# A change to a kernel

A Trainium2 kernel in raw Bass. Each change is traced through the code before it is run; then its result is given, and at the end why.

## The inputs

From the reference program:

~~~python
D_MODEL = 1024
BATCH = 1
SEQ = 256
DEPTH = 2
DEC_BATCH = 8
DEC_SEQ = 1
PAST_LEN = 1024
PAGE_SIZE = 128
BRANCH_W = D_MODEL // 2
HEAD_DIM = 64
ROPE_THETA = 500000.0
EPS = 1e-6
NEG = -1e30
FORCE = 1e9
Q_BLOCK = 128
HG_HEADS = 4
HG_K = BRANCH_W // HG_HEADS
HG_V = BRANCH_W // HG_HEADS
HG_CHUNK = 64
DSA_HEADS = BRANCH_W // HEAD_DIM
DSA_KV_HEADS = 2
IDX_HEADS = 8
IDX_DIM = 64
DSA_TOPK = 256
NSA_HEADS = BRANCH_W // HEAD_DIM
NSA_KV_HEADS = 2
CMP_BLOCK = 32
CMP_STRIDE = 16
CMP_HIDDEN = HEAD_DIM
SEL_BLOCK = 64
SEL_TOPN = 16
WINDOW = 512
DSA_KV_W = DSA_KV_HEADS * HEAD_DIM
NSA_KV_W = NSA_KV_HEADS * HEAD_DIM
IN_SPLITS = (
    HG_HEADS * HG_K, HG_HEADS * HG_K, HG_HEADS * HG_V, BRANCH_W,
    DSA_HEADS * HEAD_DIM, DSA_KV_W, DSA_KV_W, IDX_HEADS * IDX_DIM, IDX_DIM, IDX_HEADS, BRANCH_W,
    NSA_HEADS * HEAD_DIM, NSA_KV_W, NSA_KV_W, NSA_KV_W, NSA_KV_W, NSA_KV_W, NSA_KV_W, NSA_HEADS * 3, BRANCH_W,
    D_MODEL, D_MODEL, D_MODEL,
)
def setup_inputs(seed: int = 0) -> dict:
    key = jax.random.key(seed)
    ks = jax.random.split(key, 20)
    nrm = lambda k, shape, scale: scale * jax.random.normal(k, shape, jnp.float32)
    n_pages = PAST_LEN // PAGE_SIZE
    n_used = DEC_BATCH * n_pages
    n_phys = n_used + (n_used + 3) // 4
    page_table = jax.random.permutation(ks[2], n_phys)[:n_used].reshape(DEC_BATCH, n_pages).astype(jnp.int32)
    wc = min(WINDOW, PAST_LEN)
    return {
        'x_prompt': nrm(ks[0], (BATCH, SEQ, D_MODEL), 1.0),
        'x_sample': nrm(ks[1], (DEC_BATCH, DEC_SEQ, D_MODEL), 1.0),
        'cache_kv': nrm(ks[3], (DEPTH, n_phys, PAGE_SIZE, CACHE_W), 1.0),
        'page_table': page_table,
        'state_win': nrm(ks[4], (DEPTH, DEC_BATCH, wc, WIN_W), 1.0),
        'state_hgrn': nrm(ks[5], (DEPTH, DEC_BATCH, HG_HEADS, HG_K, HG_V), 0.3),
        'norm_g': 1.0 + nrm(ks[6], (DEPTH, D_MODEL), 0.02),
        'w_in': nrm(ks[7], (DEPTH, D_MODEL, IN_COLS), D_MODEL ** -0.5),
        'hgrn_lb_logits': nrm(ks[8], (DEPTH, HG_HEADS * HG_K), 0.5),
        'hgrn_onorm_g': 1.0 + nrm(ks[9], (DEPTH, HG_HEADS * HG_V), 0.02),
        'dsa_qk_norm_g': 1.0 + nrm(ks[10], (DEPTH, 2, HEAD_DIM), 0.02),
        'dsa_idx_k_norm_g': 1.0 + nrm(ks[11], (DEPTH, IDX_DIM), 0.02),
        'nsa_qk_norm_g': 1.0 + nrm(ks[12], (DEPTH, 4, HEAD_DIM), 0.02),
        'nsa_cmp_pe': nrm(ks[13], (DEPTH, 2, CMP_BLOCK, HEAD_DIM), 0.1),
        'nsa_cmp_w1': nrm(ks[14], (DEPTH, 2, CMP_BLOCK * HEAD_DIM, CMP_HIDDEN), (CMP_BLOCK * HEAD_DIM) ** -0.5),
        'nsa_cmp_b1': nrm(ks[15], (DEPTH, 2, CMP_HIDDEN), 0.01),
        'nsa_cmp_w2': nrm(ks[16], (DEPTH, 2, CMP_HIDDEN, HEAD_DIM), CMP_HIDDEN ** -0.5),
        'w_branch': nrm(ks[17], (DEPTH, 3, BRANCH_W, D_MODEL), BRANCH_W ** -0.5),
        'w_out': nrm(ks[18], (DEPTH, D_MODEL, D_MODEL), D_MODEL ** -0.5),
    }
def setup_inputs(seed=0):
    import zlib
    import numpy as np
    out = dict(_drawn_inputs(seed))
    spreads = {}
    factors = {'hgrn_onorm_g': 5.776,
     'dsa_qk_norm_g': 7.088,
     'dsa_idx_k_norm_g': 6.094,
     'nsa_qk_norm_g': 4.405,
     'nsa_cmp_pe': 5.228,
     'nsa_cmp_b1': 43.758}
    for name, (base, spread) in spreads.items():
        noise = np.random.default_rng([zlib.crc32(name.encode()), seed]).standard_normal(out[name].shape)
        drawn = base * np.exp(spread * noise) if base else spread * noise
        out[name] = jnp.asarray(drawn.astype(out[name].dtype))
    for name, factor in factors.items():
        out[name] = (out[name] * factor).astype(out[name].dtype)
    return out
~~~

## The kernel

This version passes the check below. Parts that the changes do not touch are left out, as marked.

~~~python
import numpy as np
import concourse.bass as bass
from concourse import mybir
from contextlib import ExitStack
F32 = mybir.dt.float32
I32 = mybir.dt.int32
ALU = mybir.AluOpType
ACT = mybir.ActivationFunctionType
AXX = mybir.AxisListType.X
D = 1024
LP = 256
NS = 8
LT = LP + NS
# ... lines 14 to 20 left out
KD = D // 128
# ... lines 22 to 32 left out
ROWS = NS * NH
# ... lines 34 to 41 left out
Z_IQ, Z_DQ, Z_NQ, Z_IK, Z_DK, Z_NCK, Z_NSK, Z_NWK, Z_NCV, Z_IW, Z_NBG, Z_HF, Z_HQ = (
# ... lines 43 to 106 left out
LAST_IN_SLOT = {SLOT_AT[_n][0]: _n for _n in STREAM}
CONST = {}
# ... lines 109 to 115 stand in the diff
NCONST = _off
NFIRST = 4 * 128
def constants():
    c = {n: np.zeros((128, w), np.float32) for n, (_, w) in CONST.items()}
    p = np.arange(128)
    c["ident"][:] = np.eye(128)
    c["head_ones"][:] = (p[:, None] // HD == p[None, :] // HD) / HD
    c["ones"][:] = 1
# ... lines 124 to 128 left out
    pos = np.concatenate([np.arange(LP), np.full(NS, PAST)]).astype(np.float32)
    inv = np.float32(500000.0) ** (-np.arange(half, dtype=np.float32) / half)
    ang = (pos[None, :] * inv[:, None]).astype(np.float32).astype(np.float64)
    c["cos"][:] = 1
    for b in (0, HD):
        for r in (0, half):
            c["cos"][b + r:b + r + half] = np.cos(ang)
            c["sin"][b + r:b + r + half] = np.sin(ang)
# ... lines 137 to 142 left out
    q, k = p[:, None], np.arange(LP)[None, :]
    c["causal"][:, :128] = np.where(k[:, :128] <= q, 0, NEG)
    c["causal"][:, 128:] = np.where(k <= q + 128, 0, NEG)
    end = np.arange(NCP) * CS + CB - 1
    for i in range(2):
        ok = end[None, :] <= q + 128 * i
        c["cmp_add"][:, i * NCP:(i + 1) * NCP] = np.where(ok, 0, NEG)
# ... lines 150 to 155 stand in the diff
                               - np.maximum(cs[:, None], ss[None, :]), 0, None) / CB
    c["group_sum"][:] = p[:, None] % ROWS // 4 == np.arange(ROWS)[None, :] // 4
    forced = np.isin(np.arange(NSEL), (0, NSEL - 2, NSEL - 1))
    c["not_forced"][:] = ~forced
    c["forced"][:] = forced * FORCE
    c["order"][:] = np.arange(NSEL) + 1
    return np.concatenate([c[n] for n in CONST], axis=1)
def branch_gate_rows():
    m = np.zeros((24, 3, 4, 128), np.float32)
# ... lines 165 to 168 left out
def hybrid_step(nc, x_prompt, x_sample, cache_kv, page_table, state_win, state_hgrn, norm_g, w_in,
# ... lines 170 to 173 left out
    with ctx:
# ... lines 175 to 181 left out
        hT = sb("hT", [128, KD, LT])
# ... lines 183 to 206 left out
        pt = sb("pt", [1, NS * NPG], I32)
        st = sb("st", [128, 64])
# ... lines 209 to 215 stand in the diff
            assert off + n <= ARENA, (off, shape)
            v = arena[0:rows, off:off + n]
            if len(shape) == 2:
                v = v.rearrange("p (a b) -> p a b", a=shape[0])
            if len(shape) == 3:
                v = v.rearrange("p (a b c) -> p a b c", a=shape[0], b=shape[1])
            if len(shape) == 4:
                v = v.rearrange("p (a b c d) -> p a b c d", a=shape[0], b=shape[1], c=shape[2])
            return v
# ... lines 225 to 236 stand in the diff
        acc = at(12960, 384)
        msk = at(13728, 384)
# ... lines 239 to 249 left out
        S = at(14112, NS, 4, 128)
        E_ = at(18208, 4, LP)
# ... lines 252 to 254 left out
        kT = at(23360, 4, LT)
        fT = at(24416, 4, LT)
# ... lines 257 to 299 left out
        def K(name, rows=128):
            o, w = CONST[name]
            return cst[0:rows, o:o + w]
        ident, head_ones, ones, rot = K("ident"), K("head_ones"), K("ones"), K("rot")
        lvl = K("levels").rearrange("p (l t) -> p l t", l=8).bitcast(I32)
        causal = K("causal")
        ps = ctx.enter_context(nc.psum_tensor("ps", [128, 8, 512], F32))
        all_steps = []
        class Steps:
            def __init__(self, name, steps, lead=0):
                self.sem, self.steps, self.done, self.lead = sem(name), list(steps), 0, lead
                self.n = len(self.steps)
                all_steps.append(self)
            def __call__(self, r, step):
                return r * self.n + (self.steps.index(step) + 1 + self.lead * self.n)
            def before(self, r, step):
                assert self.lead
                return r * self.n + (self.steps.index(step) + 1)
            def mark(self, step):
                assert self.steps[self.done % len(self.steps)] == step, (step, self.steps, self.done)
                self.done += 1
                return 1
# ... lines 322 to 335 left out
        proj_ready, proj_free = sem("proj_ready"), sem("proj_free")
# ... lines 337 to 343 left out
        grp_p = Steps("grp_p", ["rot iq", "ss k", "rot k", "ss dq", "rot dq", "ss nq", "rot nq"])
# ... lines 345 to 353 left out
        skey_p = Steps("skey_p", sum([[f"T {u}"] + [f"dot {u - 1}"] * (u > 0) for u in range(4)], []) + ["dot 3"], lead=1)
        skey_a = Steps("skey_a", [f"T {u}" for u in range(4)])
# ... lines 356 to 363 stand in the diff
        at_a = Steps("at_a", [f"e 0{t}{g}" for t, g in GH] + sum([[f"pt {a}{t}{g}" for t, g in GH] + [f"e {a + 1}{t}{g}" for t, g in GH] * (a < 2)
                                                                 for a in range(3)], []))
# ... lines 366 to 373 left out
        pg_a = Steps("pg_a", sum([[f"K {w}"] + [f"C {w}"] * (w % NU < 4) for w in range(NW)], []))
# ... lines 375 to 386 left out
        ga_v = Steps("ga_v", [f"b {a} {d}" for a in range(3) for d in range(KD)])
        block = ctx.enter_context(nc.Block())
# ... lines 389 to 394 stand in the diff
            return (row[:, t, 128:256], row[:, t, 704:832], wrow[:, t, 128:256])[a]
        def slab_view(name):
# ... lines 397 to 461 left out
        def _(sp):
# ... lines 463 to 466 left out
            def small_loads(l):
# ... lines 468 to 475 left out
                for i, (kv, c) in enumerate(((0, 0), (0, HD), (1, 0))):
                    sp.dma_start(w2[:, i, c:c + HD], nsa_cmp_w2[l, kv]).then_inc(small_in, 16)
            sp.wait_ge(init_done, 2)
            small_loads(0)
            for l in range(DEPTH):
                l1 = bass.ds(l, 1)
                def send(name):
# ... lines 483 to 486 left out
                    if at_ >= NSLOT:
                        old = STREAM[at_ - NSLOT]
                        if old in SLAB_OF:
                            sp.wait_ge(proj_ready, l * NJOB + LAST_JOB[old])
# ... lines 491 to 516 left out
                for h in range(4):
                    sp.dma_start(S[:, :, h, :], state_hgrn[l1, :, h].rearrange("a s k v -> k (a s) v")).then_inc(S_in, 16)
                for name in GATES[3:] + STREAM[len(SLABS):len(SLABS) + 3]:
                    send(name)
                for kv in range(2):
                    for k in range(2):
                        sp.dma_start(w1[:, kv, :, k * HD:k * HD + HD],
                                     nsa_cmp_w1[l, kv].rearrange("(k t q) c -> k q t c", k=2, t=ST)[k]).then_inc(w1_in, 16)
# ... lines 525 to 550 left out
            sp.wait_ge(y_out, 80)
        @block.gpsimd
        def _(pool):
# ... lines 554 to 559 stand in the diff
            for l in range(DEPTH):
                l1 = bass.ds(l, 1)
                one = lambda ap: ap.rearrange("a t c -> (a t) c")
# ... lines 563 to 572 left out
                pool.dma_start(one(s_win[l1, :, WIN - 1, :]), wrow[0:NS, 2, :]).then_inc(rows_out, 16)
                pool.dma_start(s_win[l1, :, 0:WIN - 1, :].rearrange("a s w c -> (a s) w c"),
# ... lines 575 to 581 stand in the diff
                        for g, h in enumerate(halves):
                            nc.gpsimd.tensor_copy(XP[h2, kv, :, g * NPB:(g + 1) * NPB],
                                                  Z[h, z, 0:LP].rearrange("p (n t u) -> p t n u", t=ST, u=2)[:, :, :, u])
                        nc.gpsimd.tensor_copy(XP[h2, kv, :, 2 * NPB:], peT[h2, kv, :].rearrange("p (k t u) -> p t k u", t=ST, u=2)[:, :, :, u])
# ... lines 586 to 604 left out
        def _(pe):
# ... lines 606 to 621 left out
            for k in range(KD):
# ... lines 623 to 625 left out
                nc.tensor.transpose(ps[:, k, LP:LT], xsr[:, c], ident[0:NS, 0:NS]).then_inc(nx_p.sem, nx_p.mark(f"xT {k}"))
# ... lines 627 to 631 left out
            for l in range(DEPTH):
                def project(name, only=None):
# ... lines 634 to 637 left out
                    for j, job in enumerate(jobs):
                        if only not in (None, j):
                            continue
                        n = JOB_AT[name, j]
                        pe.wait_ge(proj_free, l * NJOB + (n + 1))
                        if is_T(job):
                            for k in range(KD):
                                if n == 0:
                                    pe.wait_ge(norm_v.sem, norm_v(l, f"hT {k}"))
                                last = mm(ps[0:job[3], n % 2, 0:LT], v[:, k, job[2]:job[2] + job[3]], hT[:, k, :], start=(k == 0), stop=(k == KD - 1))
                            last.then_inc(proj_ready, 1)
                        else:
                            o, width = job[2], job[3]
                            for t in range(2):
                                for k in range(KD):
                                    last = mm(ps[:, n % 2, t * 256:t * 256 + width], hT[:, k, t * 128:t * 128 + 128],
# ... lines 654 to 659 stand in the diff
                            last.then_inc(proj_ready, 1)
                def group(step):
# ... lines 662 to 665 left out
                    if kind == "ss":
# ... lines 667 to 671 left out
                        last.then_inc(grp_p.sem, grp_p.mark(f"ss {name}"))
# ... lines 673 to 675 left out
                    else:
                        jl = max(JOB_AT[nm, j] for nm in ("iq0", "iq1") for j in range(2))
                        pe.wait_ge(proj_free, l * NJOB + (jl + 3))
# ... lines 679 to 749 left out
                Zq = Z[:, Z_HQ:Z_HQ + 4, :]
                pe.wait_ge(hg_v.sem, hg_v(l, "f"))
# ... lines 752 to 755 left out
                last.then_inc(hg_p.sem, hg_p.mark("a diag"))
                for i in range(8):
                    pe.wait_ge(hg_v.sem, hg_v(l, f"m {i}"))
                    b = 4 if i % 2 == 0 else 2
                    m = M_[:, i % 2, :].rearrange("p (h t) -> p h t", h=4)
                    if i < 7:
                        pe.wait_ge(hg_v.sem, hg_v(l, f"a {i - 2}" if i >= 2 else "a diag"))
# ... lines 763 to 769 left out
                    last.then_inc(hg_p.sem, hg_p.mark(f"a {i}"))
                    project(*next(gates))
                project(*next(gates))
                pe.wait_ge(hg_v.sem, hg_v(l, "a 6"))
                pe.wait_ge(hg_a.sem, hg_a(l, "far"))
                pe.wait_ge(proj_free, l * NJOB + JOB_AT["hi1", 0] + 4)
                for h in range(4):
                    c = slice(h * 128, h * 128 + 128)
                    mm(ps[:, 6, c], HV[:, 0, c], AT[:, 0, h, :], start=True, stop=True)
                    mm(ps[:, 7, c], HV[:, 0, c], AT[:, 2, h, :], start=True, stop=False)
                    last = mm(ps[:, 7, c], HV[:, 1, c], AT[:, 1, h, :], start=False, stop=True)
                last.then_inc(hg_p.sem, hg_p.mark("o"))
                project(*next(gates))
                pe.wait_ge(hg_v.sem, hg_v(l, "m 8"))
                kf = M_[:, 0, :].rearrange("p (h t) -> p h t", h=4)
                for t in range(2):
                    for h in range(4):
# ... lines 787 to 793 stand in the diff
                kft = M_[:, 1, :].rearrange("p (t c) -> p t c", t=2)
                for h in range(4):
                    c = slice(h * 128, h * 128 + 128)
                    mm(ps[:, 4, c], kft[:, 0, c], HV[:, 0, c], start=True, stop=False)
# ... lines 798 to 835 stand in the diff
                        for g, r in enumerate(halves):
                            q = Z[r, zq + j, t * 128:t * 128 + 128]
                            if t == 0:
                                last = mm(ps[:, g, j * 128:j * 128 + 128], q, Z[r, zk, 0:128], start=True, stop=True)
# ... lines 840 to 847 stand in the diff
                        for g in range(2):
                            pe.wait_ge(at_v.sem, at_v(l, f"n {a}{t}{g}"))
                            x = SX[t][:, g, :].rearrange("p (j s) -> p j s", j=4)
                            for kb in range(t + 1):
                                for j in range(4):
                                    last = nc.tensor.transpose(ps[:, (g, 2 + 2 * g + kb)[t], j * 128:j * 128 + 128], x[:, j, kb * 128:kb * 128 + 128], ident)
                            last.then_inc(at_p.sem, at_p.mark(f"t {a}{t}{g}"))
                        pe.wait_ge(at_a.sem, at_a(l, f"pt {a}{t}1"))
                        if a < 2:
# ... lines 857 to 864 stand in the diff
                        last.then_inc(at_p.sem, at_p.mark(f"o {a}{t}"))
                pe.wait_ge(at_v.sem, at_v(l, "ev 21"))
                pe.wait_ge(windows, l + 1)
                pe.wait_ge(w1_in, l * 64 + 64)
                for kv in range(2):
                    for t in range(ST):
                        last = mm(ps[:, kv, 0:2 * NPB + 2], w1[:, kv, t, :], XP[:, kv, t, :], start=(t == 0), stop=(t == ST - 1))
                    last.then_inc(cp_p.sem, cp_p.mark(f"h {kv}"))
# ... lines 873 to 903 left out
                def page_scores(w):
                    s, j = w // NU, w % NU
                    pe.wait_ge(pg_a.sem, pg_a(l, f"K {w}"))
# ... lines 907 to 917 left out
                def compress(g, part):
                    kv = part // 2
# ... lines 920 to 932 left out
                for w in range(NW):
# ... lines 934 to 936 left out
                    if w >= 2:
                        pe.wait_ge(pg_a.sem, pg_a(l, f"K {w - 2}"))
# ... lines 939 to 983 left out
                nc.tensor.transpose(ps[0:NCS, 4, 0:ROWS], sc4[0:ROWS, 0:NCS], ident[0:ROWS, 0:ROWS]).then_inc(dc_p.sem, dc_p.mark("t cmp"))
                pe.wait_ge(dc_a.sem, dc_a(l, "t cmp"))
                mm(ps[halves[1], 3, 0:NSEL], PTc[0:NCS, :], K("cover", NCS), start=True, stop=True).then_inc(dc_p.sem, dc_p.mark("imp"))
# ... lines 987 to 998 left out
                nc.tensor.transpose(ps[0:NS, 4, 384:448], dr[0:ROWS, 32:32 + NS], ident[0:ROWS, 0:ROWS]).then_inc(dc_p.sem, dc_p.mark("PT"))
# ... lines 1000 to 1077 left out
        def _(act):
            A = nc.scalar.activation
            def copy(out, in_, scale=1.0):
                return A(out, in_, ACT.Copy, scale=scale)
# ... lines 1082 to 1084 left out
            act.sem_inc(proj_free, 2)
            for l in range(DEPTH):
                for k in range(KD):
                    act.wait_ge(nx_v.sem, nx_v(l, f"x {k}"))
                    A(SQX[:, k, :], xT[:, k, :], ACT.Square).then_inc(norm_a.sem, norm_a.mark(f"sq {k}"))
# ... lines 1090 to 1092 left out
                A(rstd, rstd, ACT.Exp, scale=-0.5).then_inc(norm_a.sem, norm_a.mark("rstd"))
                if l == 0:
                    act.wait_ge(lb_v, 1)
                    A(lbl[:, 0:DEPTH, :], lbl[:, 0:DEPTH, :], ACT.Exp).then_inc(lb_a, 1)
                def evacuate(name, only=None):
                    for j, job in enumerate(SLAB_OF[name][2]):
# ... lines 1099 to 1101 left out
                        act.wait_ge(proj_ready, l * NJOB + (n + 1))
                        src = ps[0:min(job[3], 128), n % 2, 0:LT]
                        if name[:2] == "hf":
                            A(fT[:, job[1] - Z_HF, :], src, ACT.Sigmoid)
                            A(kT[:, job[1] - Z_HF, :], src, ACT.Sigmoid, scale=-1.0).then_inc(proj_free, 1)
                            continue
                        if job[0] == "Y":
                            copy(Y[:, job[1] // 4, job[1] % 4, :], src).then_inc(proj_free, 1)
                            continue
                        if job[1] in SQUARES and job[0] == "T":
                            b, i, group = SQUARES[job[1]]
                            copy(Z[:, job[1], :], src)
                            A(SQ[b][:, i, :], src, ACT.Square).then_inc(proj_free, 1)
                            if job[1] == (Z_NWK if group == "k" else GROUPS[group][0] + 3):
                                act.drain().then_inc(grp_a.sem, grp_a.mark(f"sq {group}"))
                            continue
                        if job[0] == "T":
                            A(Z[0:job[3], job[1], :], src, ACT.Silu if name[:2] == "hq" else ACT.Copy).then_inc(proj_free, 1)
                            continue
                        dst = {"rows": row, "win": wrow, "hv": HV}[job[1]]
# ... lines 1122 to 1127 stand in the diff
                    act.wait_ge(grp_p.sem, grp_p(l, f"ss {name}"))
                    A(T1[:, 0:n, :], ps[:, 2:2 + n, 0:LT], ACT.Ln, bias=epsb[:, :])
                    act.drain()
                    A(T1[:, 0:n, :], T1[:, 0:n, :], ACT.Exp, scale=-0.5).then_inc(grp_a.sem, grp_a.mark(f"rs {name}"))
                for name in FRONT:
                    if name in SLAB_OF:
                        evacuate(name)
                    elif name[:2] == "ss":
# ... lines 1136 to 1149 left out
                copy(iwP, ps[:, 2, 0:2 * NH].rearrange("p (t h) -> p t h", t=2), IW_SCALE).then_inc(pidx_a.sem, pidx_a.mark("iw"))
# ... lines 1151 to 1154 left out
                for h in range(NH):
# ... lines 1156 to 1158 left out
                    A(RL[:, h % 2, :], ps[:, 4 + h % 2, 0:384], ACT.Relu).then_inc(pidx_a.sem, pidx_a.mark(f"relu {h}"))
# ... lines 1160 to 1171 left out
                act.drain().then_inc(hg_a.sem, hg_a.mark("gates"))
                evacuate("hi0")
                act.wait_ge(skey_p.sem, skey_p(l, "dot 3"))
                A(RI.rearrange("p (b c) -> p b c", b=2), ps[0:ROWS, 6:8, :], ACT.Relu).then_inc(sidx_a.sem, sidx_a.mark("relu"))
                evacuate("hi1")
                act.wait_ge(sidx_p.sem, sidx_p(l, "flat"))
                copy(work[:, 0:PAST].rearrange("p (b c) -> p b c", b=2), ps[0:NS, 2:4, :]).then_inc(sidx_a.sem, sidx_a.mark("flat"))
                gates = iter(GATE_JOBS)
                act.wait_ge(hg_v.sem, hg_v(l, "f"))
                A(D_, fT[:, :, 0:LP], ACT.Ln).then_inc(hg_a.sem, hg_a.mark("ln"))
                DE = (E_, D_)
                for i in range(9):
                    act.wait_ge(hg_v.sem, hg_v(l, f"d {i}"))
                    A(DE[i % 2], DE[i % 2], ACT.Exp).then_inc(hg_a.sem, hg_a.mark(f"e {i}"))
                    if i:
                        evacuate(*next(gates))
                act.wait_ge(hg_p.sem, hg_p(l, "a 7"))
                copy(AT[:, 2, :, :], ps[:, 6, :].rearrange("p (h t) -> p h t", h=4)).then_inc(hg_a.sem, hg_a.mark("far"))
                evacuate(*next(gates))
                act.wait_ge(hg_p.sem, hg_p(l, "o"))
                for t in range(2):
                    last = copy(HO[:, :, t * 128:t * 128 + 128], ps[:, 6 + t, :].rearrange("p (h t) -> p h t", h=4))
                last.then_inc(hg_a.sem, hg_a.mark("o"))
                evacuate(*next(gates))
# ... lines 1196 to 1202 stand in the diff
                evacuate(*next(gates))
# ... lines 1204 to 1217 stand in the diff
                    for t, g in GH:
                        act.wait_ge(at_v.sem, at_v(l, f"s {a}{t}{g}"))
                        x = SX[t][:, g, :].rearrange("p (j s) -> p j s", j=4)
                        c = 8 * t + 4 * g
                        for j in range(4):
                            A(x[:, j, :], x[:, j, :], ACT.Exp, bias=st[:, c + j:c + j + 1], accum_out=sa[:, c + j:c + j + 1])
                        act.drain().then_inc(at_a.sem, at_a.mark(f"e {a}{t}{g}"))
                exps(0)
                for a in range(3):
                    for t, g in GH:
# ... lines 1228 to 1235 left out
                        copy(PT[t][:, g, :].rearrange("p (b c) -> p b c", b=n), ps[:, b:b + n, :]).then_inc(at_a.sem, at_a.mark(f"pt {a}{t}{g}"))
                    if a < 2:
                        exps(a + 1)
                for kv in range(2):
                    act.wait_ge(cp_p.sem, cp_p(l, f"h {kv}"))
                    copy(hB[:, kv, :], ps[HD:128, kv, 0:2 * NPB + 2]).then_inc(cp_a.sem, cp_a.mark(f"hb {kv}"))
                silu_gates(slice(2, 3))
                for kv in range(2):
                    act.wait_ge(cp_v.sem, cp_v(l, f"sum {kv}"))
                    A(hidP[:, kv, :], hS[:, kv, 0:2 * NPB], ACT.Silu, bias=hbias[0:HD, kv:kv + 1]).then_inc(cp_a.sem, cp_a.mark(f"hid {kv}"))
                for kv in range(2):
                    act.wait_ge(cp_p.sem, cp_p(l, f"out {kv}"))
# ... lines 1248 to 1251 left out
                    last.then_inc(cp_a.sem, cp_a.mark(f"out {kv}"))
                act.wait_ge(cp_v.sem, cp_v(l, "s"))
                A(SC, SC, ACT.Exp).then_inc(cp_a.sem, cp_a.mark("e"))
                act.wait_ge(cp_p.sem, cp_p(l, "t"))
                copy(PTC[0:NCP].rearrange("p h t -> p (h t)").rearrange("p (b c) -> p b c", b=4), ps[0:NCP, 0:4, :]).then_inc(cp_a.sem, cp_a.mark("t"))
                A(nbs[0:24, :], Z[32:56, Z_IW, :], ACT.Exp, scale=-1.0).then_inc(cp_a.sem, cp_a.mark("nb"))
                def shift(g):
                    act.wait_ge(dc_p.sem, dc_p(l, f"h {g}"))
                    copy(hbd, ps[HD:128, 7, :].rearrange("p (x n) -> p x n", x=8)[:, :, 1:]).then_inc(dc_a.sem, dc_a.mark(f"hb {g}"))
# ... lines 1261 to 1265 left out
                def take_compressed(g):
                    act.wait_ge(dc_p.sem, dc_p(l, f"w {g}"))
                    copy(ckd[:, 2 * g:2 * g + 2, :].rearrange("p b n -> p (b n)"), ps[:, 7, 0:2 * NCS])
                    copy(CV[0:NCS, 2 * g:2 * g + 2, :].rearrange("p b n -> p (b n)"), ps[0:NCS, 7, 128:384]).then_inc(dc_a.sem, dc_a.mark(f"c {g}"))
                for w in range(NW):
# ... lines 1271 to 1274 left out
                    copy(KT[:, w % 2, :], ps[:, 3 + 2 * (w % 2), :]).then_inc(pg_a.sem, pg_a.mark(f"K {w}"))
# ... lines 1276 to 1298 left out
                copy(PTc[0:NCS, :], ps[0:NCS, 4, 0:ROWS]).then_inc(dc_a.sem, dc_a.mark("t cmp"))
# ... lines 1300 to 1309 left out
                for a in range(3):
                    for d in range(KD):
# ... lines 1312 to 1314 left out
                        A(sig[:, d, :], ps[:, 4 + d % 2, 0:LT], ACT.Sigmoid).then_inc(ga_a.sem, ga_a.mark(f"m {a} {d}"))
            for t in range(2):
                act.wait_ge(y_p.sem, y_p(0, f"y {4 * t + 3}"))
                copy(xr[:, 0, t * 512:t * 512 + 512], ps[:, 4 + t, :]).then_inc(y_a.sem, y_a.mark(f"y {t}"))
        @block.vector
        def _(ve):
            TT, TS, STT, TC = nc.vector.tensor_tensor, nc.vector.tensor_scalar, nc.vector.scalar_tensor_tensor, nc.vector.tensor_copy
# ... lines 1322 to 1340 left out
            def lower_bounds():
# ... lines 1342 to 1345 left out
                TT(lbl[:, 0:DEPTH, :], lbl[:, 0:DEPTH, :], st[:, 0:4].unsqueeze(1).to_broadcast([128, DEPTH, 4]), ALU.subtract).then_inc(lb_v, 1)
# ... lines 1347 to 1354 left out
            for l in range(DEPTH):
                ve.wait_ge(norm_a.sem, norm_a(l, "rstd"))
                for k in range(KD):
                    STT(hT[:, k, :], xT[:, k, :], gx[:, k:k + 1], rstd, ALU.mult, ALU.mult).then_inc(norm_v.sem, norm_v.mark(f"hT {k}"))
                if l == 0:
                    lower_bounds()
                for name in ("iq", "k", "dq", "nq"):
# ... lines 1362 to 1373 left out
                    TT(x, T1[:, 0:n, :], T2[:, 0:n, :], ALU.add).then_inc(grp_v.sem, grp_v.mark(f"zr {name}"))
# ... lines 1375 to 1424 left out
                ve.wait_ge(hg_a.sem, hg_a(l, "gates"))
# ... lines 1426 to 1429 left out
                ve.drain().then_inc(hg_v.sem, hg_v.mark("f"))
                ve.wait_ge(hg_a.sem, hg_a(l, "ln"))
                for h in range(4):
                    nc.vector.tensor_tensor_scan(cb[:, h, :], K("chunk_reset"), D_[:, h, :], 0.0, ALU.mult, ALU.add)
# ... lines 1434 to 1437 left out
                def decays(i):
# ... lines 1439 to 1468 left out
                    ve.drain().then_inc(hg_v.sem, hg_v.mark(f"d {i}"))
                def merge(i, banks, level):
                    ve.wait_ge(hg_p.sem, hg_p(l, "a diag" if i < 0 else f"a {i}"))
# ... lines 1472 to 1475 left out
                    ve.drain().then_inc(hg_v.sem, hg_v.mark("a diag" if i < 0 else f"a {i}"))
                decays(0)
                merge(-1, 2, 7)
                for i in range(9):
                    if i < 8:
                        decays(i + 1)
                    ve.wait_ge(hg_a.sem, hg_a(l, f"e {i}"))
# ... lines 1483 to 1490 left out
                    ve.drain().then_inc(hg_v.sem, hg_v.mark(f"m {i}"))
                    if 1 <= i <= 7:
                        merge(i - 1, 4 if (i - 1) % 2 == 0 else 2, i - 1)
                fq = FQ.rearrange("p h x -> p (h x)")
# ... lines 1495 to 1519 stand in the diff
                    for g in range(2):
                        x = SX[t][:, g, :].rearrange("p (j s) -> p j s", j=4)
                        c = 8 * t + 4 * g
                        if t == 0:
                            STT(x, ps[:, g, :].rearrange("p (j s) -> p j s", j=4), SCALE, m[:, 0:128].unsqueeze(1).to_broadcast([128, 4, 128]), ALU.mult, ALU.add)
                        else:
                            STT(x, ps[:, 2 + 2 * g:4 + 2 * g, :].rearrange("p c (j s) -> p (c j) s", j=2), SCALE, m[:, 128:384].unsqueeze(1).to_broadcast([128, 4, 256]), ALU.mult, ALU.add)
# ... lines 1527 to 1529 left out
                def out_of_psum(a, t):
                    ve.wait_ge(at_p.sem, at_p(l, f"o {a}{t}"))
                    o, c = ps[:, 6 + t, :].rearrange("p (j t) -> p j t", j=4), slice(t * 128, t * 128 + 128)
# ... lines 1533 to 1544 left out
                ve.wait_ge(hg_a.sem, hg_a(l, "rs"))
# ... lines 1546 to 1560 left out
                for kv in range(2):
                    ve.wait_ge(cp_a.sem, cp_a(l, f"hb {kv}"))
                    TT(hS[:, kv, 0:2 * NPB + 1], ps[0:HD, kv, 0:2 * NPB + 1], hB[:, kv, 1:2 * NPB + 2], ALU.add)
                    ve.drain()
                    TT(hbias[0:HD, kv:kv + 1], hS[:, kv, 2 * NPB:2 * NPB + 1], b1[0:HD, kv:kv + 1], ALU.add)\
                        .then_inc(cp_v.sem, cp_v.mark(f"sum {kv}"))
# ... lines 1567 to 1575 left out
                TT(scb, scb, st[:, 0:16].unsqueeze(2).to_broadcast([128, 16, NCP]), ALU.subtract).then_inc(cp_v.sem, cp_v.mark("s"))
# ... lines 1577 to 1616 left out
                def join(g):
                    ve.wait_ge(dc_a.sem, dc_a(l, f"hb {g}"))
                    TT(hsd, ps[0:HD, 7, :].rearrange("p (x n) -> p x n", x=8)[:, :, 0:NCS], hbd, ALU.add).then_inc(dc_v.sem, dc_v.mark(f"sum {g}"))
# ... lines 1620 to 1738 left out
                for d in range(KD):
                    ve.wait_ge(ga_p.sem, ga_p(l, f"o {d}"))
                    TT(xT[:, d, :], xT[:, d, :], ps[:, d % 4, 0:LT], ALU.add).then_inc(nx_v.sem, nx_v.mark(f"x {d}"))
# ... lines 1742 to 1778 left out
~~~

## The check

Each version is built for the chip and then run in the instruction-level simulator with its race detector on. The run must end, and the outputs must be finite and agree with the reference within bounds. A version can fail by a data race, a semaphore race, a deadlock, NaN or inf, wrong values, a read of memory that it has not written, or a refusal by the build. The simulator fills memory that was never written with NaN and refuses most reads of bytes that still belong to an earlier tile. The race detector takes semaphore waits and drains, with what follows from them, as order. Queue order serves between TensorE's matmuls and transposes, except in the row-tile case below; on another engine it does not order a compute instruction's write after an earlier compute instruction's read, whatever the distance. It also counts as data races, when nothing orders them, two engines on one PSUM bank and 32-partition quadrant, reads included; two matmuls from different row tiles of one tiling mode into one bank and quadrant; and two Pool instructions in which different Q7 cores both read or both write the same 16 partitions, the cores being counted from each operand's start partition. A wait on an engine's compute instruction covers its earlier compute instructions. Most reads of SBUF or PSUM bytes last written under another tensor's name are refused, padding included.

## Change 1, to the kernel above

~~~diff
--- before.py
+++ after.py
@@ -109,7 +109,7 @@
 _off = 0
 for _name, _w in (("ident", 128), ("head_ones", 128), ("ones", 128), ("rot", 128), ("cos", LT), ("sin", LT),
                   ("levels", 8 * 128), ("causal", 384), ("cmp_add", 2 * NCP), ("cmp_mul", 2 * NCP),
-                  ("chunk_reset", LP), ("seq_rows", ROWS), ("own_s", NS),
+                  ("chunk_reset", LP), ("seq_rows", ROWS), ("own_s", NS), ("own_32", NS),
                   ("cover", NSEL), ("group_sum", ROWS), ("not_forced", NSEL), ("forced", NSEL), ("order", NSEL)):
     CONST[_name] = (_off, _w)
     _off += _w
@@ -150,6 +150,7 @@
         c["cmp_mul"][:, i * NCP:(i + 1) * NCP] = ok
     c["chunk_reset"][:] = (np.arange(LP) % 64 != 0)
     c["seq_rows"][:NS] = np.arange(NS)[:, None] == np.arange(ROWS)[None, :] // NH
+    c["own_32"][:] = p[:, None] % 32 == np.arange(NS)[None, :]
     c["own_s"][:] = p[:, None] % ROWS // NH == np.arange(NS)[None, :]
     cs, ss = np.arange(NCS) * CS, np.arange(NSEL) * SB
     c["cover"][:NCS] = np.clip(np.minimum(cs[:, None] + CB, ss[None, :] + SB)
@@ -209,7 +210,7 @@
         spare = sb("spare", [128, 1])
         epsb = sb("epsb", [128, 1])
         sa = sb("sa", [128, 64])
-        ARENA = 30480
+        ARENA = 30472
         arena = sb("arena", [128, ARENA])
         def at(off, *shape, rows=128):
             n = int(np.prod(shape))
@@ -225,12 +226,9 @@
         Z = at(0, NZ, LT)
         row = at(7392, 3, CW)
         wrow = at(9888, 3, 2 * 128)
-        HK = at(12192, 512)[0:NS]
-        VD = tuple(at(o, NS, 128)[0:NS] for o in (12704, 18208, 19232, 12704))
+        HVs, HK, od, dqk, FQ = at(11680, 128), at(11808, 128), at(11936, 128), at(12064, NS), at(12192, 4, ROWS)
+        VD = at(18208, NS, 128)
         HSQ = at(26528, 4 * LT)
-        od = at(27584, 512)[0:NS]
-        FQ = at(28096, 4, ROWS)
-        dqk = at(28352, 4, NS)[0:NS]
         HO = at(25472, 4, LT)
         HV = at(10656, 3, BW)
         RL = at(12192, 2, 384)
@@ -356,8 +354,8 @@
         LV = list(range(9))
         hg_a = Steps("hg_a", ["gates", "ln"] + [f"e {i}" for i in LV] + ["far", "o", "kfT", "kd", "sfin", "od", "odT", "sq", "ln ss", "rs"])
         hg_v = Steps("hg_v", ["f", "d 0", "a diag"] + sum([[f"d {i + 1}"] * (i < 8) + [f"m {i}"]
-                     + [f"a {i - 1}"] * (1 <= i <= 7) for i in LV], []) + ["fq", "vd 0", "vd 1", "dqk", "vd 2", "sn 0", "vd 3", "sn 1", "sn 2", "sn 3"])
-        hg_p = Steps("hg_p", ["a diag"] + [f"a {i}" for i in range(8)] + ["o", "kfT", "kd", "sfin", "qk", "od", "kv 0", "odT", "kv 1", "kv 2", "ss", "kv 3"])
+                     + [f"a {i - 1}"] * (1 <= i <= 7) for i in LV], []) + ["fq", "vd", "dqk", "sn 0", "sn 1"])
+        hg_p = Steps("hg_p", ["a diag"] + [f"a {i}" for i in range(8)] + ["o", "kfT", "kd", "sfin", "qk", "od", "kv 0", "odT", "kv 1", "ss"])
         GH = [(t, g) for t in range(2) for g in range(2)]
         at_p = Steps("at_p", ["s 00", "s 01"] + sum([sum([[f"t {a}{t}{g}" for g in range(2)] + [f"s {a + 1}{t}"] * (a < 2) + [f"o {a}{t}"]
                                                          for t in range(2)], []) for a in range(3)], []))
@@ -389,6 +387,8 @@
         cosb = lambda n: K("cos").unsqueeze(1).to_broadcast([128, n, LT])
         sinb = lambda n: K("sin").unsqueeze(1).to_broadcast([128, n, LT])
         halves = (slice(0, HD), slice(HD, 128))
+        eight = [slice(32 * h, 32 * h + NS) for h in range(4)]
+        all4 = slice(0, 96 + NS)
         seq_cols = slice(LP, LT)
         attn = [(0, Z_DQ, Z_DK), (1, Z_NQ, Z_NSK), (2, Z_NQ, Z_NWK)]
         def values(a, t):
@@ -554,6 +554,7 @@
             nc.gpsimd.memset(w2[:, :, :], 0.0)
             nc.gpsimd.memset(QF[:, :, :], 0.0)
             nc.gpsimd.memset(QC[:, :, :], 0.0)
+            nc.gpsimd.memset(HVs, 0.0)
             pool.drain().then_inc(init_done, 1)
             pool.wait_ge(pages_in, 16)
             pages = page_numbers(pool, 1)
@@ -575,7 +576,7 @@
                                state_win[l1, :, 1:WIN, :].rearrange("a s w c -> (a s) w c")).then_inc(win_out, 16)
                 pool.wait_ge(hg_a.sem, hg_a(l, "sfin"))
                 pool.dma_start(p_hgrn[l1, 0].rearrange("a h k v -> k (a h) v"), cb[:, :, 0:128]).then_inc(hg_out, 16)
-                pool.wait_ge(hg_v.sem, hg_v(l, "sn 3"))
+                pool.wait_ge(hg_v.sem, hg_v(l, "sn 1"))
                 pool.dma_start(s_hgrn[l1].rearrange("a s h k v -> k (a s) h v"), S[:, :, :, :]).then_inc(hs_out, 16)
                 for u, h2 in enumerate(halves):
                     for kv, z in enumerate((Z_NCK, Z_NCV)):
@@ -654,6 +655,13 @@
                                               v[:, k, o:o + width], start=(k == 0), stop=(k == KD - 1))
                             last.then_inc(proj_ready, 1)
                             pe.wait_ge(proj_free, l * NJOB + (n + 2))
+                            if job[1] == "hv":
+                                for k in range(KD):
+                                    for i in range(2):
+                                        last = mm(ps[eight[job[4] // 128 + i], (n + 1) % 2, 0:128], hT[:, k, seq_cols],
+                                                  v[:, k, i * 128:i * 128 + 128], start=(k == 0), stop=(k == KD - 1))
+                                last.then_inc(proj_ready, 1)
+                                continue
                             for k in range(KD):
                                 last = mm(ps[0:NS, (n + 1) % 2, 0:width], hT[:, k, seq_cols], v[:, k, o:o + width],
                                           start=(k == 0), stop=(k == KD - 1))
@@ -787,7 +795,7 @@
                         last = nc.tensor.transpose(ps[:, 2 + t, h * 128:h * 128 + 128], kf[:, h, t * 128:t * 128 + 128], ident)
                 last.then_inc(hg_p.sem, hg_p.mark("kfT"))
                 for h in range(4):
-                    last = nc.tensor.transpose(ps[0:NS, 5, h * 128:h * 128 + 128], kT[:, h, seq_cols], ident)
+                    last = mm(ps[eight[h], 5, 0:128], kT[:, h, seq_cols], ident, start=True, stop=True)
                 last.then_inc(hg_p.sem, hg_p.mark("kd"))
                 project(*next(gates))
                 pe.wait_ge(hg_a.sem, hg_a(l, "kfT"))
@@ -798,38 +806,34 @@
                     last = mm(ps[:, 4, c], kft[:, 1, c], HV[:, 1, c], start=False, stop=True)
                 last.then_inc(hg_p.sem, hg_p.mark("sfin"))
                 for h in range(4):
-                    last = mm(ps[0:NS, 2, h * NS:(h + 1) * NS], Zq[:, h, seq_cols], kT[:, h, seq_cols], start=True, stop=True)
+                    last = mm(ps[eight[h], 2, 0:NS], Zq[:, h, seq_cols], kT[:, h, seq_cols], start=True, stop=True)
                 last.then_inc(hg_p.sem, hg_p.mark("qk"))
                 project(*next(gates))
                 pe.wait_ge(S_in, l * 64 + 64)
                 pe.wait_ge(hg_v.sem, hg_v(l, "dqk"))
                 pe.wait_ge(hg_a.sem, hg_a(l, "kd"))
+                for s in range(NS):
+                    for h in range(4):
+                        mm(ps[eight[h], 5, 128:256], FQ[:, h, s * NS:(s + 1) * NS], S[:, s, h, :], start=(s == 0), stop=False)
                 for h in range(4):
-                    c = slice(h * 128, h * 128 + 128)
-                    for s in range(NS):
-                        mm(ps[0:NS, 5, c], FQ[:, h, s * NS:(s + 1) * NS], S[:, s, h, :], start=(s == 0), stop=False)
-                    last = mm(ps[0:NS, 5, c], dqk[:, h, :], HV[0:NS, 2, c], start=False, stop=True)
+                    last = mm(ps[eight[h], 5, 128:256], dqk[eight[h], :], HVs[eight[h], :], start=False, stop=True)
                 last.then_inc(hg_p.sem, hg_p.mark("od"))
-                def outer(h):
-                    pe.wait_ge(hg_v.sem, hg_v(l, f"vd {h}" if h < 2 else f"sn {h - 2}"))
-                    if h > 1:
-                        pe.wait_ge(hg_v.sem, hg_v(l, f"vd {h}"))
-                    for i in range(2):
-                        last = mm(ps[:, (2, 6)[h % 2] + i, :], HK[:, h * 128:h * 128 + 128], VD[h][:, 4 * i:4 * i + 4, :], start=True, stop=True)
-                    last.then_inc(hg_p.sem, hg_p.mark(f"kv {h}"))
+                def outer(i):
+                    for h in range(4):
+                        last = mm(ps[:, (2, 3, 6, 7)[h], :], HK[eight[h], :], VD[eight[h], 4 * i:4 * i + 4, :], start=True, stop=True)
+                    last.then_inc(hg_p.sem, hg_p.mark(f"kv {i}"))
+                pe.wait_ge(hg_v.sem, hg_v(l, "vd"))
                 outer(0)
                 pe.wait_ge(hg_a.sem, hg_a(l, "od"))
                 for h in range(4):
-                    last = nc.tensor.transpose(ps[:, 4, h * NS:(h + 1) * NS], od[:, h * 128:h * 128 + 128], ident[0:NS, 0:NS])
+                    last = nc.tensor.transpose(ps[:, 4, h * NS:(h + 1) * NS], od[eight[h], :], ident[eight[h], eight[h]])
                 last.then_inc(hg_p.sem, hg_p.mark("odT"))
+                pe.wait_ge(hg_v.sem, hg_v(l, "sn 0"))
                 outer(1)
-                outer(2)
                 pe.wait_ge(hg_a.sem, hg_a(l, "sq"))
-                pe.wait_ge(hg_v.sem, hg_v(l, "sn 2"))
                 for i in range(3):
-                    last = mm(ps[:, 3 + i, 0:352], ones, HSQ[:, i * 352:(i + 1) * 352], start=True, stop=True)
+                    last = mm(ps[:, (4, 5, 1)[i], 0:352], ones, HSQ[:, i * 352:(i + 1) * 352], start=True, stop=True)
                 last.then_inc(hg_p.sem, hg_p.mark("ss"))
-                outer(3)
                 def scores(a, t):
                     _, zq, zk = attn[a]
                     for j in range(4):
@@ -840,8 +844,9 @@
                             else:
                                 last = mm(ps[:, 2 + 2 * g + j // 2, (j % 2) * 256:(j % 2) * 256 + 256], q, Z[r, zk, 0:256], start=True, stop=True)
                     last.then_inc(at_p.sem, at_p.mark(f"s {a}{t}"))
+                pe.wait_ge(hg_a.sem, hg_a(l, "ln ss"))
                 scores(0, 0)
-                pe.wait_ge(hg_a.sem, hg_a(l, "ln ss"))
+                pe.wait_ge(hg_v.sem, hg_v(l, "sn 1"))
                 scores(0, 1)
                 for a in range(3):
                     for t in range(2):
@@ -857,8 +862,6 @@
                             scores(a + 1, t)
                         if a:
                             pe.wait_ge(at_v.sem, at_v(l, f"ev {a - 1}{t}"))
-                        else:
-                            pe.wait_ge(hg_v.sem, hg_v(l, "sn 3"))
                         for kb in range(t + 1):
                             for g, r in enumerate(halves):
                                 last = mm(ps[r, 6 + t, :], values(a, kb)[:, r], PT[t][:, g, kb * 512:kb * 512 + 512], start=(kb == 0), stop=(kb == t))
@@ -1122,6 +1125,12 @@
                         w, o = job[3], job[4]
                         copy(dst[:, 0:2, o:o + w], ps[:, n % 2, :].rearrange("p (t c) -> p t c", t=2)[:, :, 0:w]).then_inc(proj_free, 1)
                         act.wait_ge(proj_ready, l * NJOB + (n + 2))
+                        if job[1] == "hv":
+                            for i in range(2):
+                                r = eight[o // 128 + i]
+                                last = copy(HVs[r, :], ps[r, (n + 1) % 2, 0:128])
+                            last.then_inc(proj_free, 1)
+                            continue
                         copy(dst[0:NS, 2, o:o + w], ps[0:NS, (n + 1) % 2, 0:w]).then_inc(proj_free, 1)
                 def roots(name):
                     n = GROUPS[name][1]
@@ -1196,7 +1205,7 @@
                 act.wait_ge(hg_p.sem, hg_p(l, "kfT"))
                 copy(M_[:, 1, :].rearrange("p (b c) -> p b c", b=2), ps[:, 2:4, :]).then_inc(hg_a.sem, hg_a.mark("kfT"))
                 act.wait_ge(hg_p.sem, hg_p(l, "kd"))
-                copy(HK, ps[0:NS, 5, :]).then_inc(hg_a.sem, hg_a.mark("kd"))
+                copy(HK[all4], ps[all4, 5, 0:128]).then_inc(hg_a.sem, hg_a.mark("kd"))
                 evacuate(*next(gates))
                 act.wait_ge(hg_p.sem, hg_p(l, "sfin"))
                 copy(cb[:, :, 0:128], ps[:, 4, :].rearrange("p (h v) -> p h v", h=4)).then_inc(hg_a.sem, hg_a.mark("sfin"))
@@ -1204,14 +1213,15 @@
                 act.drain()
                 silu_gates(slice(0, 2))
                 act.wait_ge(hg_p.sem, hg_p(l, "od"))
-                copy(od, ps[0:NS, 5, :]).then_inc(hg_a.sem, hg_a.mark("od"))
+                copy(od[all4], ps[all4, 5, 128:256]).then_inc(hg_a.sem, hg_a.mark("od"))
                 act.wait_ge(hg_p.sem, hg_p(l, "odT"))
                 copy(HO[:, :, seq_cols], ps[:, 4, 0:4 * NS].rearrange("p (h s) -> p h s", h=4)).then_inc(hg_a.sem, hg_a.mark("odT"))
                 act.drain()
                 A(HSQ, HO.rearrange("p h t -> p (h t)"), ACT.Square).then_inc(hg_a.sem, hg_a.mark("sq"))
                 act.wait_ge(hg_p.sem, hg_p(l, "ss"))
                 hsq = HSQ.rearrange("p (i c) -> p i c", i=3)
-                A(hsq, ps[:, 3:6, 0:352], ACT.Ln, scale=1.0 / 128, bias=epsb[:, :]).then_inc(hg_a.sem, hg_a.mark("ln ss"))
+                A(hsq[:, 0:2, :], ps[:, 4:6, 0:352], ACT.Ln, scale=1.0 / 128, bias=epsb[:, :])
+                A(hsq[:, 2, :], ps[:, 1, 0:352], ACT.Ln, scale=1.0 / 128, bias=epsb[:, :]).then_inc(hg_a.sem, hg_a.mark("ln ss"))
                 act.drain()
                 A(HSQ, HSQ, ACT.Exp, scale=-0.5).then_inc(hg_a.sem, hg_a.mark("rs"))
                 def exps(a):
@@ -1495,25 +1505,19 @@
                 ve.memset(fq, 0.0)
                 ve.drain()
                 TT(FQ[:, :, 0:ROWS:NS + 1], Z[:, Z_HQ:Z_HQ + 4, seq_cols], fT[:, :, seq_cols], ALU.mult).then_inc(hg_v.sem, hg_v.mark("fq"))
-                def diagonal_values(h):
-                    TT(VD[h], HV[0:NS, 2:3, h * 128:h * 128 + 128].to_broadcast([NS, NS, 128]),
-                       ident[0:NS, 0:NS].unsqueeze(2).to_broadcast([NS, NS, 128]), ALU.mult).then_inc(hg_v.sem, hg_v.mark(f"vd {h}"))
-                diagonal_values(0)
-                diagonal_values(1)
+                TT(VD[all4], HVs[all4].unsqueeze(1).to_broadcast([96 + NS, NS, 128]),
+                   K("own_32")[all4].unsqueeze(2).to_broadcast([96 + NS, NS, 128]), ALU.mult).then_inc(hg_v.sem, hg_v.mark("vd"))
                 ve.wait_ge(hg_p.sem, hg_p(l, "qk"))
-                TT(dqk, ps[0:NS, 2, 0:4 * NS].rearrange("p (h s) -> p h s", h=4), ident[0:NS, 0:NS].unsqueeze(1).to_broadcast([NS, 4, NS]), ALU.mult)\
-                    .then_inc(hg_v.sem, hg_v.mark("dqk"))
-                diagonal_values(2)
+                TT(dqk[all4], ps[all4, 2, 0:NS], K("own_32")[all4], ALU.mult).then_inc(hg_v.sem, hg_v.mark("dqk"))
                 ve.wait_ge(S_in, l * 64 + 64)
-                for h in range(4):
-                    ve.wait_ge(hg_p.sem, hg_p(l, f"kv {h}"))
-                    b = (2, 6)[h % 2]
-                    for s in range(NS):
-                        STT(S[:, s, h, :], S[:, s, h, :], fT[:, h, LP + s:LP + s + 1], ps[:, b + s // 4, (s % 4) * 128:(s % 4) * 128 + 128],
-                            ALU.mult, ALU.add)
-                    ve.drain().then_inc(hg_v.sem, hg_v.mark(f"sn {h}"))
-                    if h == 0:
-                        diagonal_values(3)
+                for i in range(2):
+                    ve.wait_ge(hg_p.sem, hg_p(l, f"kv {i}"))
+                    for h in range(4):
+                        for s in range(4):
+                            x = S[:, 4 * i + s, h, :]
+                            c = LP + 4 * i + s
+                            STT(x, x, fT[:, h, c:c + 1], ps[:, (2, 3, 6, 7)[h], s * 128:s * 128 + 128], ALU.mult, ALU.add)
+                    ve.drain().then_inc(hg_v.sem, hg_v.mark(f"sn {i}"))
                 def masked(a, t):
                     ve.wait_ge(at_p.sem, at_p(l, f"s {a}{t}"))
                     m = msk if a == 0 else causal
~~~

### Trace

1. The hunks, in order.
- CONST gains `own_32`, 8 columns, 1 where `p % 32 == s`.
- `ARENA` 30480 to 30472.
- New views: `HVs` 11680..11808, `HK` 11808..11936, `od` 11936..12064, `dqk` 12064..12072, `FQ` 12192..12448 (4×64), `VD` 18208..19232, all on 128 rows.
- `hg_v` tail becomes fq, vd, dqk, sn 0, sn 1; `hg_p` tail becomes kv 0, odT, kv 1, ss.
- `eight[h]` is partitions 32h..32h+8; `all4` is 0..104.
- Pool: `memset(HVs, 0.0)` at init; the `s_hgrn` store waits on "sn 1".
- PE `project`: "hv" sample rows go to `ps[eight[..], (n+1)%2, 0:128]`.
- PE kd, qk, od write `ps[eight[h], 5 or 2, ...]`; `outer(i)` uses banks 2, 3, 6, 7; odT transposes `od[eight[h], :]` into bank 4; ss uses banks 4, 5, 1.
- PE waits: "ln ss" moves before `scores(0, 0)`, "sn 1" before `scores(0, 1)`; the "sn 3" wait goes.
- ACT: copies to `HVs`, `HK[all4]`, `od[all4]`; Ln split into banks 4:6 and 1.
- DVE: one `VD` product, `dqk[all4]`, two "sn" rounds.

2. Space. `cst` grows by 8×4 = 32 bytes per partition and `arena` shrinks by 32 bytes; the total is unchanged. `HV = at(10656, 3, BW)` spans 10656..12192, and its third row, 11680..12192, is where `HVs`, `HK`, `od` and `dqk` now sit. The printed readers of `HV[0:NS, 2, ...]` are all removed. `own_32` comes after `ident`..`rot`, so `NFIRST` keeps its meaning.

3. Step lists. PE marks kd, sfin, qk, od, kv 0, odT, kv 1, ss; DVE marks fq, vd, dqk, sn 0, sn 1. Both match their lists, so `mark` asserts nothing. The "hv" branch keeps two `proj_ready` and two `proj_free` increments per job, as the old path did. Any cycle? PE "od" needs "dqk", which needs "qk"; "kv 0" needs "vd"; "sn 0" needs "kv 0"; "kv 1" needs "sn 0"; "odT" needs ACT "od". Each wait points backwards, so no deadlock forms.

4. The "hv" projection. For `job[4]` = 0 the groups sit on partitions 0..8 and 32..40; for 256 on 64..72 and 96..104. The two groups interleave over k = 0..7 in one bank, each with `start=(k == 0)`. Does the second start clear the first group? The Trainium skill, page "PSUM — Partial Sum Buffer", gives the zero region as bank × written quadrants, and these are different quadrants. K is 128, so both are the same row tile. `v[:, k, i*128:...]` drops `o = job[2]`; the job table that gives `o` for "hv" is left out.

5. kd, qk, od groups. kd is `kT[:, h, seq_cols]` (128×8) against `ident`, giving 8×128 in quadrant h of bank 5. qk gives 8×8 in quadrant h of bank 2. od: s = 0 starts each quadrant's group in columns 128:256, s = 1..7 add, and the final matmul adds with K = 8. That final matmul has operands at partition 32h, so h = 0..3 are four row tiles, but outputs go to quadrant h of bank 5, one quadrant each. The rule needs the same bank and quadrant; it is not met. Bank 5 is free of ACT's kd read by `pe.wait_ge(hg_a.sem, hg_a(l, "kd"))`.

6. Reads over `all4`. `copy(HK[all4], ps[all4, 5, 0:128])`, `copy(od[all4], ps[all4, 5, 128:256])` and `TT(dqk[all4], ps[all4, 2, 0:NS], ...)` also read partitions 8..31, 40..63, 72..95. Were they written? Bank 2 was filled on 128 partitions by the kfT transposes just before. Bank 5 took `ps[:, k, LP:LT]` and is read at `ps[:, 4 + h % 2, 0:384]` for the Relu earlier in the layer, so columns 0:256 hold earlier results on all partitions, under the same name `ps`. The stale rows go into `HK`, `od`, `dqk` rows that PE never reads, since it takes `[eight[h]]` only. `HVs[all4]` gap rows were zeroed by the Pool memset, ordered by `pool.drain().then_inc(init_done, 1)`; in layer 1 they hold whatever other arena views left, which lands only in unread `VD` rows.

7. `VD` and `outer`. `VD` overlays `E_` (18208..19232), as the old `VD[1]` did; DVE writes it after "m 8" and a drain. `outer(0)`: h = 0, 1, 2, 3 use row tiles 0, 32, 64, 96 (K = 8) and write all 128 partitions of banks 2, 3, 6, 7, one bank per row tile. `outer(1)` repeats the mapping after `pe.wait_ge(hg_v.sem, hg_v(l, "sn 0"))`, which covers DVE's reads. Banks 2 and 3 were released by "dqk" and "kfT", banks 6 and 7 by ACT "o", which precedes "kd". These accesses are ordered.

8. The odT transposes. The loop is `nc.tensor.transpose(ps[:, 4, h * NS:(h + 1) * NS], od[eight[h], :], ident[eight[h], eight[h]])`. Input and identity start at partitions 0, 32, 64, 96 with 8 rows each. The Trainium skill, page "TensorE: Matmul & The Clock Gate", states that a transpose is a matmul and that the row tile follows the operands' start partition. So:
- h = 0: row tile 0, bank 4, columns 0:8, partitions 0..128;
- h = 1: row tile 32, bank 4, columns 8:16, partitions 0..128;
- h = 2: row tile 64, columns 16:24; h = 3: row tile 96, columns 24:32, same bank.
All four have the same shape, hence one tiling mode, and all write the four quadrants of bank 4. Is there a wait between them? The only one, `pe.wait_ge(hg_a.sem, hg_a(l, "od"))`, stands before the loop, and only the last carries an increment. Before the change `od` lay on partitions 0..8, one row tile, where queue order served. Now queue order does not serve, and disjoint columns do not help: the PSUM page says writes from different row tiles of one tiling mode into one bank × quadrant collide. The pair h = 0 and h = 1 in layer 0 is an unordered bank conflict on every schedule.

9. The rest. ss writes banks 4 and 5 after "sq", which follows ACT's "odT" and "od" reads. Bank 1 is a projection bank; its last `evacuate` precedes "sq" on ACT's queue, covered by that wait. DVE works in banks 2, 3, 6, 7 meanwhile. `scores(0, 0)` writes banks 0 and 1 after "ln ss", which now covers the bank 1 read. `scores(0, 1)` writes banks 2..5 after "sn 1", and that wait also stands in for the removed "sn 3" wait guarding banks 6 and 7. ACT's odT read of bank 4 runs beside `outer(1)` in other banks.

10. Weighing. The earlier places close on printed lines, apart from the unseen `o` of step 4, which could only show in the final values. The fault of step 8 is certain and is met in layer 0, at the second odT transpose, before any output is compared. The forecast is a data race on PSUM bank 4 between row tiles.

Verdict before the run: it fails with a data race (chance of passing: 6 in 100).

### Result

The version failed with a data race.

~~~text
PsumBankConflict: PSUM bank conflict (core 0): PE WRITE(ps) and the earlier PE WRITE(ps) both use PSUM bank 4, partitions 0-31, and nothing orders them: the earlier instruction is PE instruction #740 and engine PE is only synchronized with PE instructions through #735. PSUM collision: two Tensor Engine matmuls from different row tiles (stationary operands at SBUF partitions 0 and 32, tiling mode 32x128) write the same PSUM bank quadrant (partitions 0-127 and 0-127) without ordering. The PE array runs different row tiles of one tiling mode concurrently; on trn2 this is NRT error 1004 (PSUM_COLLISION) at 4 or more fp32 columns per matmul and silently wrong sums at 1-2 columns.
Prior Instruction I-4657 :  PE Matmult wait:S[hg_a]>=17 out=[dt.float32@ps_set+2048:[[4096, 128], [1, 8]]] in=[dt.float32@cst_set:[[2976, 8], [1, 8]], dt.float32@arena_set+11936:[[30472, 8], [1, 128]]] start_tensor_calc=True stop_tensor_calc=True is_transpose=True tile_size=(32, 128) tile_position=(0, 0) 
Current Instruction I-4658 :  PE Matmult out=[dt.float32@ps_set+2056:[[4096, 128], [1, 8]]] in=[dt.float32@cst_set+95264:[[2976, 8], [1, 8]], dt.float32@arena_set+987040:[[30472, 8], [1, 128]]] start_tensor_calc=True stop_tensor_calc=True is_transpose=True tile_size=(32, 128) tile_position=(32, 0) 
~~~

## Trying a fix

Step 8 found this fault. Instructions I-4657 and I-4658 are the odT transposes for h = 0 and h = 1: `od` at partitions 0 and 32, mode 32x128, `ps` bytes 2048 and 2056 of bank 4. A repair must give all four heads one row tile.

~~~diff
--- before.py
+++ after.py
@@ -826,6 +826,5 @@
                 outer(0)
                 pe.wait_ge(hg_a.sem, hg_a(l, "od"))
-                for h in range(4):
-                    last = nc.tensor.transpose(ps[:, 4, h * NS:(h + 1) * NS], od[eight[h], :], ident[eight[h], eight[h]])
+                last = nc.tensor.transpose(ps[:, 4, 0:96 + NS], od[all4], ident[all4, all4])
                 last.then_inc(hg_p.sem, hg_p.mark("odT"))
                 pe.wait_ge(hg_v.sem, hg_v(l, "sn 0"))
@@ -1216,5 +1215,5 @@
                 copy(od[all4], ps[all4, 5, 128:256]).then_inc(hg_a.sem, hg_a.mark("od"))
                 act.wait_ge(hg_p.sem, hg_p(l, "odT"))
-                copy(HO[:, :, seq_cols], ps[:, 4, 0:4 * NS].rearrange("p (h s) -> p h s", h=4)).then_inc(hg_a.sem, hg_a.mark("odT"))
+                copy(HO[:, :, seq_cols], ps[:, 4, 0:128].rearrange("p (h x) -> p h x", h=4)[:, :, 0:NS]).then_inc(hg_a.sem, hg_a.mark("odT"))
                 act.drain()
                 A(HSQ, HO.rearrange("p h t -> p (h t)"), ACT.Square).then_inc(hg_a.sem, hg_a.mark("sq"))
~~~

One transpose over 104 partitions leaves no second row tile in bank 4. Head h lands in columns 32h to 32h+8, which the ACT copy now picks. The gap rows of `od` enter the transpose, but ACT wrote them from bank 5, whose older sums should be finite, and their columns are skipped. Marks and space are unchanged. What remains is a later race in unseen overlays, or the dropped `o` of the hv projection showing in values. Chance of passing: 77 in 100.

The patched version passed the check.

The run confirms that one transpose from a single row tile, with the strided ACT copy, passes (not run on a chip). It cures the fault and keeps the change. It gives up step 6's point that PE never reads the gap rows of `od`, whose finiteness the forecast guessed from left-out lines. "`ps` bytes 2048 and 2056" is wrong: these are fp32 elements, 4×512 and 8 more. "Must give" is too strong: waits or separate banks would also serve.

## Why change 1 failed

The deciding rule comes from the message and from the Trainium skill, page "PSUM — Partial Sum Buffer": different row tiles of one tiling mode must not write one bank × quadrant without synchronization. In the earlier passing kernel `od` was `at(27584, 512)[0:NS]`, so all four transposes used one row tile and queue order served.

A chip would be harmed: each transpose writes 8 fp32 columns, and both sources give error 1004 from 4 columns up (not run on a chip).

The trace in hindsight. Step 8 decided it, with the right pair, layer, bank and rule.

Step 10 overstates with "close on printed lines, apart from the unseen `o`". Step 6 also rested on left-out lines: the quoted write `ps[:, k, LP:LT]` covers columns 256:264, and columns 0:256 of bank 5 were inferred from the Relu read. It also cited `init_done` for `HVs`, whose only printed wait is on SP.

Step 4 flagged its own gap. The trace named no second fault, and none showed. The patched version keeps the "hv" indexing, the `all4` reads and the moved waits, which settles those doubts for the check only.

To carry over. When a change spreads matmul or transpose operands over start partitions 0, 32, 64 and 96, list each instruction's row tile, output bank and quadrants. Two row tiles of one tiling mode that write the same bank × quadrant need a wait or an explicit drain between them, even at disjoint columns.
